# A change to a kernel

A Trainium2 kernel in raw Bass. Each change is traced through the code before it is run; then its result is given, and at the end why.

## The inputs

From the reference program:

~~~python
D_MODEL = 1024
BATCH = 1
SEQ = 1024
DEPTH = 1
DEC_BATCH = 8
DEC_SEQ = 16
PAST_LEN = 128
CHUNK = 64
MIX_WIDTH = D_MODEL
RMS_EPS = 1e-6
R_HEAD_DIM = 64
R_WIDTH = MIX_WIDTH // 2
R_HEADS = R_WIDTH // R_HEAD_DIM
R_DECAY_LORA = 64
R_AAA_LORA = 64
R_GATE_LORA = 160
P_RWKV = 3 * R_WIDTH + R_DECAY_LORA + R_AAA_LORA + R_GATE_LORA
R_SPLITS = (R_WIDTH, 2 * R_WIDTH, 3 * R_WIDTH, 3 * R_WIDTH + R_DECAY_LORA,
            3 * R_WIDTH + R_DECAY_LORA + R_AAA_LORA)
LN_X_EPS = 64e-5
L2_EPS = 1e-12
A_HEAD_DIM = 64
A_WIDTH = MIX_WIDTH - R_WIDTH
A_HEADS = A_WIDTH // A_HEAD_DIM
A_KV_HEADS = 2
A_GROUP = A_HEADS // A_KV_HEADS
A_KV_WIDTH = A_KV_HEADS * A_HEAD_DIM
A_SCALE = A_HEAD_DIM ** -0.5
WINDOW = 128
W_CHUNKS = WINDOW // CHUNK
BAND = (W_CHUNKS + 1) * CHUNK
P_TOTAL = P_RWKV + A_WIDTH + 2 * A_KV_WIDTH
PEER_HEADS = 8
PEER_QDIM = 256
PEER_HALF = PEER_QDIM // 2
N_KEYS = 128
N_EXPERTS = N_KEYS * N_KEYS
PEER_TOPK = 16
PEER_BLOCK = 256
~~~

The reference program's inputs, by name, type and shape:

~~~text
x_prompt: float32 [1, 1024, 1024]
x_sample: float32 [8, 16, 1024]
state_rwkv_shift: float32 [1, 8, 1, 1824]
state_rwkv_wkv: float32 [1, 8, 8, 64, 64]
cache_swa_k: float32 [1, 8, 128, 2, 64]
cache_swa_v: float32 [1, 8, 128, 2, 64]
norm_mix_g: float32 [1, 1024]
w_in: float32 [1, 1024, 2592]
rwkv_mu: float32 [1, 1824]
rwkv_w0: float32 [1, 512]
rwkv_w2: float32 [1, 64, 512]
rwkv_a0: float32 [1, 512]
rwkv_a2: float32 [1, 64, 512]
rwkv_g2: float32 [1, 160, 512]
rwkv_k_k: float32 [1, 512]
rwkv_k_a: float32 [1, 512]
rwkv_r_k: float32 [1, 8, 64]
rwkv_ln_w: float32 [1, 512]
rwkv_ln_b: float32 [1, 512]
attn_sinks: float32 [1, 8]
attn_out_g: float32 [1, 512]
w_out: float32 [1, 1024, 1024]
norm_ffn_g: float32 [1, 1024]
peer_w_q: float32 [1, 1024, 2048]
peer_key1: float32 [1, 128, 128]
peer_key2: float32 [1, 128, 128]
peer_down: float32 [1, 16384, 1024]
peer_up: float32 [1, 16384, 1024]
norm_final_g: float32 [1024]
~~~

## The kernel

This version passes the check below. Parts that the changes do not touch are left out, as marked.

~~~python
import math
from contextlib import ExitStack
import numpy as np
import concourse.bass as bass
from concourse import mybir
F32 = mybir.dt.float32
U32 = mybir.dt.uint32
ALU = mybir.AluOpType
ACT = mybir.ActivationFunctionType
AX = mybir.AxisListType
P = 128
D = 1024
SEQ = 1024
SAMPLES, STEPS = 8, 16
TOKENS = SEQ + SAMPLES * STEPS
TILES = TOKENS // P
PROMPT_TILES = SEQ // P
HEADS, HD = 8, 64
RW = HEADS * HD
LORA = 64
GLORA = 160
P_RWKV = 3 * RW + 2 * LORA + GLORA
Q0, K0, V0 = P_RWKV, P_RWKV + RW, P_RWKV + RW + 128
P_TOTAL = V0 + 128
KC = D // P
PAIRS = HEADS // 2
RMS_EPS = 1e-6
LN_EPS = 64e-5
L2_EPS = 1e-12
SCALE = HD ** -0.5
PGROUPS = 6
PG = P_TOTAL // PGROUPS
EXPERTS = 128 * 128
TOPK = 16
SLOTS = 8 * TOPK
TRI_I, TRI_X, TRI_S, IND, MASK2, MASKN, RC_COLS = 0, 128, 256, 384, 392, 648, 776
RKC, LNW, LNB, OUTG, SINK = 0, RW, 2 * RW, 3 * RW, 4 * RW
BC_COLS = 4 * RW + HEADS
NEG = -1e30
DVE_LINKS = 55
DVE_LINKS_SAMPLE = 58
ROUTE_LINKS = 43
END_LINKS = 5
class Signal:
    def __init__(self, ctx, nc, name, per=1, first=None):
        self.sem, self.per, self.first = ctx.enter_context(nc.semaphore(name)), per, first or per
    def due(self, t, k):
        return k if isinstance(t, int) and t == 0 else t * self.per + (self.first - self.per + k)
    def of(self, t):
        return self.first if isinstance(t, int) and t == 0 else self.per
class Link:
    def __init__(self, eng, ended, t):
        self.eng, self.ended, self.t, self.n = eng, ended, t, 0
    def __call__(self, ins):
        self.n += 1
        ins.then_inc(self.ended.sem, 1)
        self.eng.wait_ge(self.ended.sem, self.ended.due(self.t, self.n))
    def hold(self, ins, passed):
        self.n += 1
        ins.then_inc(self.ended.sem, 1)
        self.eng.wait_ge(self.ended.sem, self.ended.due(self.t, self.n)).then_inc(passed.sem, 1)
    def close(self):
        assert self.n == self.ended.of(self.t), (self.ended.sem, self.n, self.ended.of(self.t))
def row(vec):
    return vec.rearrange("(a n) -> a n", a=1)
def project(nc, A):
    with ExitStack() as ctx:
        def sb(name, shape, dt=F32):
            return ctx.enter_context(nc.sbuf_tensor("pj_" + name, shape, dt))
        def signal(name, per=1):
            return Signal(ctx, nc, name, per)
# ... lines 72 to 80 left out
        psT = ctx.enter_context(nc.psum_tensor("psT", [P, KC, P], F32))
        psP = ctx.enter_context(nc.psum_tensor("psP", [P, PGROUPS, 512], F32))
# ... lines 83 to 99 left out
        def _(sp):
            sp.dma_start(ident[:, :], A["ident"]).then_inc(const_loaded.sem, 16)
            sp.dma_start(gain[:, :], A["norm_mix_col"]).then_inc(const_loaded.sem, 16)
            def load(t, par, n):
                sp.wait_ge(squared.sem, t + 1)
                sp.wait_ge(transposed.sem, t + 1)
                sp.dma_start(x[:, par, :], A["x"][bass.ds(t * P, P), :]).then_inc(x_loaded[par].sem, 16)
            load(0, 0, 0)
            load(1, 1, 0)
# ... lines 109 to 120 left out
        def _(act):
# ... lines 122 to 125 left out
            def square(t, par, u):
                act.wait_ge(x_loaded[par].sem, 16 * u + 16)
                act.wait_ge(squared.sem, t + 2)
                act.activation(junk[:, :], x[:, par, :], ACT.Square,
                               accum_out=ssq[:, par:par + 1]).then_inc(squared.sem, 1)
                act.wait_ge(var_ready.sem, t + 1)
                act.activation(rstd[:, par:par + 1], ssq[:, par:par + 1], ACT.Sqrt).then_inc(std_ready.sem, 1)
            def evacuate(t, par, u):
                act.wait_ge(rstd_ready.sem, t + 1)
                act.wait_ge(stored[par].sem, 16 * u + 16)
                for g in range(0, PGROUPS, 2):
                    act.wait_ge(proj_done.sem, 12 + 6 * t + g + 1)
                    act.activation(pbuf[:, par, g * PG:(g + 1) * PG], psP[:, g, 0:PG], ACT.Copy,
                                   scale=rstd[:, par:par + 1]).then_inc(act_evac.sem, 1)
                act.wait_ge(act_evac.sem, 3 * t + 6)
                act.wait_ge(dve_evac.sem, 3 * t + 6)
                act.dma_start(out[bass.ds(P + t * P, P), :], pbuf[:, par, :]).then_inc(stored[par].sem, 16)
            square(0, 0, 0)
            with act.Fori(0, TILES // 2) as u:
# ... lines 145 to 150 left out
        def _(dve):
            dve.sem_inc(dve_evac.sem, 3)
            dve.wait_ge(const_loaded.sem, 32)
            def normalise(t, par, u):
                dve.wait_ge(squared.sem, t + 3)
                dve.tensor_scalar(ssq[:, par:par + 1], ssq[:, par:par + 1], 1.0 / D, RMS_EPS,
                                  ALU.mult, ALU.add).then_inc(var_ready.sem, 1)
                dve.wait_ge(transposed.sem, t + 3)
                dve.wait_ge(proj_done.sem, 6 * t + 6)
                for k in range(0, KC, 4):
                    dve.tensor_tensor(hT[:, par, k:k + 4, :], psT[:, k:k + 4, :],
                                      gain[:, k:k + 4].unsqueeze(2).to_broadcast([P, 4, P]),
                                      ALU.mult).then_inc(hT_ready.sem, 1)
                dve.wait_ge(std_ready.sem, t + 1)
                dve.reciprocal(rstd[:, par:par + 1], rstd[:, par:par + 1]).then_inc(rstd_ready.sem, 1)
            def evacuate(t, par, u):
                dve.wait_ge(rstd_ready.sem, t + 1)
                dve.wait_ge(stored[par].sem, 16 * u + 16)
                for g in range(1, PGROUPS, 2):
                    dve.wait_ge(proj_done.sem, 12 + 6 * t + g + 1)
                    dve.tensor_scalar(pbuf[:, par, g * PG:(g + 1) * PG], psP[:, g, 0:PG],
                                      rstd[:, par:par + 1], None, ALU.mult).then_inc(dve_evac.sem, 1)
            normalise(0, 0, 0)
            with dve.Fori(0, TILES // 2) as u:
# ... lines 175 to 182 left out
        def _(pe):
# ... lines 184 to 186 left out
            def transposes(t, par, u, first=False):
                pe.wait_ge(x_loaded[par].sem, 16 * u + 16)
                if not first:
                    pe.wait_ge(hT_ready.sem, 2 * t)
                for k in range(KC):
                    last = pe.transpose(psT[:, k, :], x[:, par, k * P:(k + 1) * P], ident[:, :])
                last.then_inc(transposed.sem, 1)
            def products(t, par, u):
                pe.wait_ge(hT_ready.sem, 2 * t + 2)
                for g in range(PGROUPS):
                    pe.wait_ge((dve_evac if g % 2 else act_evac).sem, 3 * t + g // 2 + 1)
                    for k in range(KC):
                        last = pe.matmul(psP[:, g, 0:PG], hT[:, par, k, :], w[:, k, g * PG:(g + 1) * PG],
                                         start=k == 0, stop=k == KC - 1)
                    last.then_inc(proj_done.sem, 1)
# ... lines 202 to 208 left out
            products(TILES - 1, 0, TILES // 2)
CAND = [(0, 1, 16), (1, 1, 8), (2, 1, 5), (3, 1, 4), (4, 1, 3), (5, 3, 2), (8, 8, 1)]
NCAND = sum(n * m for _, n, m in CAND)
RING = 6
GROUP = 2
GROUPS = SLOTS // GROUP
DIAGS = 4
WRING = 2
MARKS = 56
ON_VECTOR = [s for s in range(SLOTS) if s % RING == 5]
ON_PE = [s for s in range(SLOTS) if s % RING != 5]
class Experts:
    def __init__(self, group, last=None):
        self.group, self.last, self.done = group, last, 0
    def upto(self, mark):
        while self.group and self.done < min(GROUPS, GROUPS * mark // MARKS):
            self.group(self.done)
            self.done += 1
    def finish(self):
        self.upto(MARKS)
        if self.last:
            self.last()
def mix_and_route(nc, A):
    with ExitStack() as ctx:
        def sb(name, shape, dt=F32):
            return ctx.enter_context(nc.sbuf_tensor("mx_" + name, shape, dt))
        def flag(name, per=1, first=None):
            return Signal(ctx, nc, name, per, first)
        ident = sb("ident", [P, P])
# ... lines 238 to 256 left out
        work = sb("work", [P, RW])
# ... lines 258 to 260 left out
        fac = sb("fac", [P, 4, RW])
        bk = sb("bk", [P, 2, RW])
        arT = sb("arT", [P, PAIRS, 2 * P])
        bT = sb("bT", [P, PAIRS, P])
        kT = sb("kT", [P, PAIRS, P])
        pqb = sb("pqb", [P, 2, PAIRS, 2 * P])
        pqk = sb("pqk", [P, 2, PAIRS, 2 * P])
        y = sb("y", [P, RW])
        G = sb("G", [P, 4, PAIRS, P])
        H = sb("H", [P, 4, PAIRS, P])
        S = sb("S", [P, PAIRS, P])
        ast = sb("ast", [P, 8, HEADS])
        x2 = sb("x2", [P, D])
        tn = sb("tn", [P, D])
        best = sb("best", [P, 8, TOPK])
        gate = sb("gate", [P, 8, TOPK])
        expert = sb("expert", [P, SLOTS], U32)
        stat = sb("stat", [P, 4])
        def part(buf, at, shape):
            names = "abcd"[:len(buf.shape) - 1]
            flat = buf[tuple([slice(None)] * len(buf.shape))]
            if len(buf.shape) > 2:
                flat = flat.rearrange(f"p {' '.join(names)} -> p ({' '.join(names)})")
            n = math.prod(shape)
            flat = flat[:, at:at + n]
            if len(shape) == 2:
                flat = flat.rearrange("p (a b) -> p a b", b=shape[1])
            if len(shape) == 3:
                flat = flat.rearrange("p (a b c) -> p a b c", b=shape[1], c=shape[2])
            return flat
        pw, pwT = part(ex, 0, (2, HEADS, P)), part(fac, 0, (2, HEADS, P))
        X = part(p_cur, 0, (HEADS, P))
        rpT = part(p_cur, HEADS * P, (PAIRS, P))
        mu = part(pqb, 0, (P_RWKV,))
# ... lines 295 to 311 left out
        ps = ctx.enter_context(nc.psum_tensor("mx_ps", [P, 8, 512], F32))
        bank = lambda n: ps[:, n, :]
        banks = lambda n, m: ps[:, n:n + m, :].rearrange("p b n -> p (b n)")
        v_of = lambda h: xs[:, 2 * RW + h * HD:2 * RW + (h + 1) * HD]
        GB = (0, 1, 4, 5)
# ... lines 317 to 399 left out
        route_link = flag("route_dve_link", ROUTE_LINKS)
        passed = flag("dve_passed")
        handed = flag("handed")
        row_in = [flag(f"row_in{r}", 16 * len(range(r, SLOTS, RING))) for r in range(RING)]
        row_free = flag("row_free")
        dotted = flag("dotted", SLOTS)
        gelued = flag("gelued", GROUPS)
        coefs = flag("coefs", GROUPS)
        diags = flag("diags", len(ON_PE))
        pe_used = flag("pe_used", len(ON_PE))
        dve_used = flag("dve_used", len(ON_VECTOR))
# ... lines 411 to 416 left out
        def mix_sync(sp, t, m, src):
            sample = m["sample"]
            sp.wait_ge(tile_end.sem, tile_end.due(t, 4))
            sp.dma_start(p_cur[:, :], proj[bass.ds(P + src, P), :]).then_inc(p_in.sem, 16)
            sp.dma_start(xs[:, :], proj[bass.ds(P - 1 + src, P), 0:P_RWKV]).then_inc(prev_in.sem, 16)
            for dst, name in ((mu, "mu"), (w0a0[:, 0, :], "w0"), (w0a0[:, 1, :], "a0"), (kkc, "k_k"), (kac, "k_a")):
                sp.dma_start(dst, row(A[name]).to_broadcast([P, A[name].shape[0]])).then_inc(vec_in.sem, 16)
            if sample:
                sp.wait_ge(prev_in.sem, prev_in.due(t, 16))
                sp.dma_start(xs[0:P:STEPS, :], A["state_shift"]).then_inc(prev_fix.sem, 16)
                for b in range(SAMPLES):
                    sp.dma_start(m["kv"][:, b, 0:P], A["cache_k"][b]).then_inc(kv_in2.sem, 16)
                    sp.dma_start(m["kv"][:, b, P:2 * P], A["cache_v"][b]).then_inc(kv_in2.sem, 16)
                sp.dma_start(m["kv"][:, SAMPLES, :], proj[bass.ds(P + src, P), K0:P_TOTAL]).then_inc(kv_in.sem, 16)
                sp.dma_start(m["amask"][:, :], A["mask_sample"]).then_inc(mask_in.sem, 16)
                for n in range(SAMPLES):
# ... lines 433 to 443 left out
            else:
                sp.dma_start(m["kv"][:, :, :], proj[bass.ds(src, 2 * P), K0:P_TOTAL]
                             .rearrange("(n p) c -> p n c", p=P)).then_inc(kv_in.sem, 16)
                sp.dma_start(m["amask"][:, :], A["mask_prompt"][bass.ds(src, P), :]).then_inc(mask_in.sem, 16)
        def mix_scalar(act, t, m, slots):
            sample, nk = m["sample"], m["nk"]
# ... lines 450 to 467 left out
            act.wait_ge(lora_out.sem, lora_out.due(t, 2))
            act.activation(gate_r[:, :], bank(3), ACT.Copy).then_inc(gate_ready.sem, 1)
            slots.upto(5)
            act.wait_ge(cum_done.sem, cum_done.due(t, 1))
            act.activation(ex[:, 1, :], bank(4), ACT.Exp).then_inc(exps_ready.sem, 1)
            act.activation(ex[:, 2, :], bank(5), ACT.Exp, scale=-1.0).then_inc(exps_ready.sem, 1)
            act.activation(ex[:, 0, :], bank(5), ACT.Exp).then_inc(exps_ready.sem, 1)
            act.activation(ex[:, 3, :], bank(0), ACT.Exp).then_inc(exps_ready.sem, 1)
            act.activation(pc[:, :, :], blocks(ps[:, 1, 0:32], 8), ACT.Exp).then_inc(exps_ready.sem, 1)
            slots.upto(7)
            for n, dst in enumerate((arT[:, :, 0:P], arT[:, :, P:2 * P], bT[:, :, :], kT[:, :, :])):
                act.wait_ge(facT_out.sem, facT_out.due(t, n + 1))
                act.activation(dst, blocks(bank(2 + n), P), ACT.Copy).then_inc(facT_ready.sem, 1)
            for o in range(2):
                act.activation(X[:, 4 * o:4 * o + 4, 0:HD],
                               fac[:, 0, :].rearrange("p (q o c) -> p o q c", o=2, c=HD)[:, o], ACT.Copy)
            slots.upto(11)
            act.wait_ge(w0_out.sem, w0_out.due(t, 1))
            act.activation(X[:, :, HD:P], blocks(bank(4), HD), ACT.Copy).then_inc(x0_ready.sem, 1)
            for i in range(4):
                slots.upto(12 + i)
# ... lines 489 to 496 left out
            act.wait_ge(y0_out.sem, y0_out.due(t, 1))
            act.activation(y[:, :], bank(3), ACT.Copy).then_inc(y0_ready.sem, 1)
            for n in range(m["maps"]):
                slots.upto(18 + n)
# ... lines 501 to 513 left out
            act.activation(qT[:, :, :], blocks(bank(1), P), ACT.Copy)
            act.activation(m["keyT"], banks(m["kt_bank"], 3)[:, 0:nk * P], ACT.Copy).then_inc(qkT_ready.sem, 1)
            for h in range(HEADS):
                d = h % m["deep"]
                slots.upto(29 + h)
                act.wait_ge(max_ready.sem, max_ready.due(t, h + 1))
                act.activation(m["sc"][d], m["sc"][d], ACT.Exp, bias=ast[:, 2, h:h + 1],
                               scale=SCALE, accum_out=ast[:, 3, h:h + 1]).then_inc(pr_ready.sem, 1)
                act.wait_ge(prT_out.sem, prT_out.due(t, h + 1))
                act.activation(m["prT"][d], banks(m["prT_bank"][d], m["sc_banks"])[:, 0:nk * P],
                               ACT.Copy).then_inc(prT_ready.sem, 1)
            slots.upto(37)
            act.wait_ge(sink_in.sem, sink_in.due(t, 1))
# ... lines 527 to 530 left out
        def mix_vector(dve, t, m, slots):
            link = Link(dve, dve_link, t)
            sample, nk = m["sample"], m["nk"]
            B = lambda c, n: bc[:, c:c + n]
# ... lines 535 to 549 left out
            link(dve.tensor_tensor(work[:, :], kk[:, :], kk[:, :], ALU.mult))
            dve.tensor_reduce(small[:, 0, :], h3(work[:, :]), AX.X, ALU.add).then_inc(kk_ss.sem, 1)
            slots.upto(3)
            dve.wait_ge(lora_out.sem, lora_out.due(t, 1))
# ... lines 554 to 614 left out
            def state_map(n):
                dve.wait_ge(gh_out.sem, gh_out.due(t, n + 1))
                b = m["column"](n)
                for o in range(2):
                    s = slice(o * HD, (o + 1) * HD)
                    for q in range(PAIRS):
                        ins = dve.scalar_tensor_tensor(out=G[s, n % 4, q, s], in0=ident2[s, :],
                                                       scalar=pc[s, q, b:b + 1],
                                                       in1=ps[s, GB[n % 4], q * HD:(q + 1) * HD],
                                                       op0=ALU.mult, op1=ALU.add)
                ins.then_inc(g_ready.sem, 1)
            def next_state(n):
                dve.wait_ge(st_out.sem, st_out.due(t, n + 1))
                dve.wait_ge(h_ready.sem, h_ready.due(t, n + 1))
                if sample and n:
                    dve.wait_ge(s_stored.sem, 32 * n)
                dve.tensor_tensor(m["S_next"][:, :, :], blocks(bank(2 + n % 2), P), H[:, n % 4, :, :], ALU.add)\
                   .then_inc(s_ready.sem, 1)
# ... lines 633 to 690 left out
        def mix_tensor(pe, t, m, slots):
# ... lines 692 to 701 left out
            pe.matmul(bank(1), loraT[:, 0:P], w2a2[:, 0:RW], start=True, stop=True)
            pe.matmul(bank(2), loraT[:, 0:P], w2a2[:, RW:], start=True, stop=True).then_inc(lora_out.sem, 1)
            pe.matmul(bank(3), loraT[:, P:2 * P], g2a[:, :], start=True, stop=False)
            pe.matmul(bank(3), loraT[0:GLORA - P, 2 * P:3 * P], g2b[:, :], start=False, stop=True)\
# ... lines 706 to 724 left out
            pe.wait_ge(facT_ready.sem, facT_ready.due(t, 4))
            def products(left, o, first, done):
                for q in range(PAIRS):
                    last = pe.matmul(ps[:, first + q // 2, (q % 2) * 256:(q % 2) * 256 + 256],
                                     left[half(o), q, :], arT[half(o), q, :], start=True, stop=True)
                last.then_inc(done.sem, 1)
            products(bT, 0, 0, pb_out)
            products(bT, 1, 2, pb_out)
# ... lines 733 to 802 left out
            def state_product(n):
                for q in range(PAIRS):
                    last = pe.matmul(ps[:, 2 + n % 2, q * P:(q + 1) * P], G[:, n % 4, q, :], S[:, q, :],
                                     start=True, stop=True)
                last.then_inc(st_out.sem, 1)
# ... lines 808 to 844 left out
            def scores(h):
                g = h // 4
                if h >= m["deep"]:
                    pe.wait_ge(max_ready.sem, max_ready.due(t, h + 1 - m["deep"]))
                for n in range(0, nk, 4):
                    w = min(4, nk - n) * P
                    last = pe.matmul(ps[:, m["sc_bank"][h % m["deep"]] + n // 4, 0:w], qT[half(g), h % 4, :],
                                     m["keyT"][half(g), n * P:n * P + w], start=True, stop=True)
                last.then_inc(sc_out.sem, 1)
# ... lines 854 to 875 left out
        def w_block(n):
            return A["w_out"][n * P:(n + 1) * P, :] if n < KC else A["w_q"][n - KC]
        def route_sync(sp, t, xrow):
            sp.wait_ge(cat_ready.sem, cat_ready.due(t, 1))
            sp.dma_start(x2[:, :], A["x"][bass.ds(xrow, P), :]).then_inc(x_in.sem, 16)
            sp.dma_start(gain, row(A["norm_ffn"]).to_broadcast([P, D])).then_inc(gain_in.sem, 16)
            for n in range(24):
                if n >= WRING:
                    sp.wait_ge(w_used.sem, w_used.due(t, n - WRING + 1))
                sp.dma_start(wring[:, n % WRING, :], w_block(n)).then_inc(w_loaded[n % WRING].sem, 16)
        def route_scalar(act, t, slots):
            blocks = lambda ap: ap.rearrange("p (a n) -> p a n", n=P)
            slots.upto(39)
            act.wait_ge(mT_out.sem, mT_out.due(t, 1))
            act.activation(aT, blocks(banks(0, 2)), ACT.Copy).then_inc(mT_ready.sem, 1)
            slots.upto(42)
            act.wait_ge(ssq_ready.sem, ssq_ready.due(t, 1))
            act.activation(stat[:, 1:2], stat[:, 1:2], ACT.Sqrt).then_inc(std_ready.sem, 1)
            slots.upto(43)
            act.wait_ge(tT_out.sem, tT_out.due(t, 1))
            act.activation(aT, blocks(banks(0, 2)), ACT.Copy).then_inc(tT_ready.sem, 1)
            for g in range(4):
                slots.upto(44 + g)
                act.wait_ge(q_out.sem, q_out.due(t, g + 1))
                act.activation(s12[:, 4 * g:4 * g + 4, :], blocks(bank(2 + g)), ACT.Copy).then_inc(q_ready.sem, 1)
            slots.upto(48)
            for g in range(4):
                act.wait_ge(sco_out.sem, sco_out.due(t, g + 1))
                act.activation(s12[:, 4 * g:4 * g + 4, :], blocks(bank(g)), ACT.Copy).then_inc(sco_ready.sem, 1)
            slots.upto(55)
            act.wait_ge(smax_in.sem, smax_in.due(t, 1))
# ... lines 907 to 909 left out
            def weights(n):
                pe.wait_ge(w_loaded[n % WRING].sem, w_loaded[n % WRING].due(t, 16 * (n // WRING + 1)))
                return wring[:, n % WRING, :]
# ... lines 913 to 1037 left out
            link(dve.tensor_tensor(gate[:, :, :], gate[:, :, :],
                                   gsum[:, 1, :].unsqueeze(2).to_broadcast([P, 8, TOPK]), ALU.mult))
            link.close()
        none = Experts(None)
        with ExitStack() as own:
            def sb1(name, shape):
                return own.enter_context(nc.sbuf_tensor("st_" + name, shape, F32))
            NK = SAMPLES + 1
# ... lines 1046 to 1056 left out
            def _(sp):
# ... lines 1058 to 1067 left out
                for dst, src in loads:
                    sp.dma_start(dst, src).then_inc(consts.sem, 16)
                sp.wait_ge(consts.sem, 16 * len(loads))
                sp.sem_inc(tile_end.sem, 1)
                copies = ((A["shift_prompt"], proj[P + SEQ - 1:P + SEQ, 0:P_RWKV]),
# ... lines 1073 to 1079 left out
                for dst, src in copies:
                    sp.dma_start(dst, src).then_inc(consts.sem, 16)
                mix_sync(sp, 0, m, SEQ)
                sp.wait_ge(s_stored.sem, 32 * SAMPLES)
                sp.wait_ge(consts.sem, 16 * (len(loads) + len(copies)))
            @block.scalar
            def _(act):
                act.sem_inc(tile_end.sem, 1)
                mix_scalar(act, 0, m, none)
            @block.vector
            def _(dve):
                for z in (S[:, :, :], m["S_next"][:, :, :], w2a2[0:LORA, RW:], w2a2[LORA:P, 0:RW], G[:, :, :, :]):
                    dve.memset(z, 0.0)
                dve.memset(H[:, :, :, :], 0.0).then_inc(passed.sem, 1)
                dve.wait_ge(passed.sem, 1)
                dve.sem_inc(tile_end.sem, 1)
                mix_vector(dve, 0, m, none)
            @block.tensor
            def _(pe):
                pe.sem_inc(tile_end.sem, 1)
                mix_tensor(pe, 0, m, none)
        with ExitStack() as own:
            def sb2(name, shape, dt=F32):
                return own.enter_context(nc.sbuf_tensor("ex_" + name, shape, dt))
# ... lines 1104 to 1115 left out
            ge = sb2("ge", [P, SLOTS])
            coef = sb2("coef", [P, SLOTS])
            diag = sb2("diag", [P, DIAGS, P])
            rows = sb2("rows", [P, RING, 2 * D])
            def experts_gpsimd(pool, t):
                pool.wait_ge(handed.sem, handed.due(t, 1)).then_inc(row_free.sem, 1)
                for s in range(SLOTS):
                    if s >= RING:
                        used = dve_used if s in ON_VECTOR else pe_used
                        n = (ON_VECTOR if s in ON_VECTOR else ON_PE).index(s - RING)
                        credit = 1 if s in ON_VECTOR else DIAGS
                        pool.wait_ge(used.sem, used.due(t, n + 1 + credit)).then_inc(row_free.sem, 1)
                    pool.indirect_dma_start(rows[:, s % RING, :], None, A["experts"],
                                            bass.IndirectOffsetOnAxis(expert_c[:, s:s + 1], 0))\
                        .then_inc(row_in[s % RING].sem, 16)
            def experts_scalar(act, t):
                def diagonals(g):
                    act.wait_ge(coefs.sem, coefs.due(t, g + 1))
                    for s in range(g * GROUP, (g + 1) * GROUP):
                        if s in ON_PE:
                            n = ON_PE.index(s)
                            act.wait_ge(pe_used.sem, pe_used.due(t, n + 1))
                            act.activation(diag[:, n % DIAGS, :], ident[:, :], ACT.Copy, scale=coef[:, s:s + 1])\
                               .then_inc(diags.sem, 1)
                def group(g):
                    c = slice(g * GROUP, (g + 1) * GROUP)
                    act.wait_ge(dotted.sem, dotted.due(t, (g + 1) * GROUP))
                    act.activation(ge[:, c], u[:, c], ACT.Gelu).then_inc(gelued.sem, 1)
                    if g:
                        diagonals(g - 1)
                def last():
                    diagonals(GROUPS - 1)
                    act.wait_ge(ssq2_ready.sem, ssq2_ready.due(t, 1))
                    act.activation(stat[:, 3:4], stat[:, 3:4], ACT.Sqrt).then_inc(std2_ready.sem, 1)
                return Experts(group, last)
            def experts_tensor(pe, t):
                def add(g):
                    for s in range(g * GROUP, (g + 1) * GROUP):
                        if s in ON_PE:
                            n = ON_PE.index(s)
                            pe.wait_ge(diags.sem, diags.due(t, n + 1))
                            for c in range(2):
                                last = pe.matmul(bank(6 + c), diag[:, n % DIAGS, :],
                                                 rows[:, s % RING, D + c * 512:D + (c + 1) * 512],
                                                 start=n == 0, stop=n == len(ON_PE) - 1)
                            last.then_inc(pe_used.sem, 1)
                def group(g):
                    if g:
                        add(g - 1)
                return Experts(group, lambda: add(GROUPS - 1))
            def experts_vector(dve, t):
                dve.wait_ge(y_stored.sem, y_stored.due(t, 16))
                dve.tensor_copy(gate_c[:, :], gate[:, :, :].rearrange("p h k -> p (h k)"))
                dve.tensor_copy(expert_c[:, :], expert[:, :]).then_inc(handed.sem, 1)
                dve.tensor_copy(tnc[:, :], tn[:, :])
                dve.tensor_copy(x2c[:, :], x2[:, :]).then_inc(end_link.sem, 1)
                dve.wait_ge(end_link.sem, end_link.due(t, 1))
                def coefficients(g):
                    c = slice(g * GROUP, (g + 1) * GROUP)
                    dve.wait_ge(gelued.sem, gelued.due(t, g + 1))
                    dve.tensor_tensor(coef[:, c], ge[:, c], gate_c[:, c], ALU.mult).then_inc(coefs.sem, 1)
                    for s in range(g * GROUP, (g + 1) * GROUP):
                        if s in ON_VECTOR:
                            dve.wait_ge(coefs.sem, coefs.due(t, g + 1))
                            dve.wait_ge(dve_used.sem, dve_used.due(t, ON_VECTOR.index(s) + 1))
                            dve.scalar_tensor_tensor(out=x2c[:, :], in0=rows[:, s % RING, D:2 * D],
                                                     scalar=coef[:, s:s + 1], in1=x2c[:, :],
                                                     op0=ALU.mult, op1=ALU.add).then_inc(dve_used.sem, 1)
                def group(g):
                    for s in range(g * GROUP, (g + 1) * GROUP):
                        r = s % RING
                        dve.wait_ge(row_in[r].sem, row_in[r].due(t, 16 * (s // RING + 1)))
                        dve.tensor_tensor_reduce(out=rows[:, r, 0:D], in0=rows[:, r, 0:D], in1=tnc[:, :],
                                                 scale=1.0, scalar=0.0, op0=ALU.mult, op1=ALU.add,
                                                 accum_out=u[:, s:s + 1]).then_inc(dotted.sem, 1)
                    if g:
                        coefficients(g - 1)
                def last():
                    coefficients(GROUPS - 1)
                    link = Link(dve, end_link, t)
                    link.n = 1
                    dve.wait_ge(dve_used.sem, dve_used.due(t, len(ON_VECTOR) + 1))
                    dve.wait_ge(pe_used.sem, pe_used.due(t, len(ON_PE) + DIAGS))
                    link(dve.tensor_tensor(x2c[:, :], x2c[:, :], banks(6, 2), ALU.add))
                    link(dve.tensor_tensor_reduce(out=tnc[:, :], in0=x2c[:, :], in1=x2c[:, :], scale=1.0, scalar=0.0,
                                                  op0=ALU.mult, op1=ALU.add, accum_out=stat[:, 2:3]))
                    dve.tensor_scalar(stat[:, 3:4], stat[:, 2:3], 1.0 / D, RMS_EPS, ALU.mult, ALU.add)\
                       .then_inc(ssq2_ready.sem, 1)
                    dve.wait_ge(std2_ready.sem, std2_ready.due(t, 1))
                    link(dve.reciprocal(stat[:, 3:4], stat[:, 3:4]))
                    link(dve.scalar_tensor_tensor(out=tnc[:, :], in0=x2c[:, :], scalar=stat[:, 3:4], in1=gain_f[:, :],
                                                  op0=ALU.mult, op1=ALU.mult))
                    dve.sem_inc(y_ready.sem, 1)
                    link.close()
                return Experts(group, last)
            def store_y(sp, t):
                sp.wait_ge(y_ready.sem, y_ready.due(t, 1))
                sp.dma_start(A["y"][bass.ds(t * P, P), :], tnc[:, :]).then_inc(y_stored.sem, 16)
            block = own.enter_context(nc.Block())
            T = PROMPT_TILES
# ... lines 1216 to 1235 left out
            @block.gpsimd
            def _(pool):
                with pool.Fori(0, T + 1) as t:
                    experts_gpsimd(pool, t)
            @block.scalar
            def _(act):
                route_scalar(act, 0, none)
                act.sem_inc(tile_end.sem, 1)
                with act.Fori(0, T) as t:
                    slots = experts_scalar(act, t)
                    mix_scalar(act, t + 1, m, slots)
                    route_scalar(act, t + 1, slots)
                    slots.finish()
                    act.wait_ge(std2_ready.sem, std2_ready.due(t, 1))
                    act.sem_inc(tile_end.sem, 1)
                experts_scalar(act, T).finish()
# ... lines 1252 to 1266 left out
            def _(pe):
                pe.sem_inc(pe_used.sem, DIAGS)
                route_tensor(pe, 0, none)
                pe.sem_inc(tile_end.sem, 1)
                with pe.Fori(0, T) as t:
                    slots = experts_tensor(pe, t)
                    mix_tensor(pe, t + 1, m, slots)
                    route_tensor(pe, t + 1, slots)
                    slots.finish()
                    pe.wait_ge(pe_used.sem, pe_used.due(t, len(ON_PE) + DIAGS))
                    pe.sem_inc(tile_end.sem, 1)
                experts_tensor(pe, T).finish()
def build(nc, A):
    A["proj"] = nc.dram_tensor("proj_rows", (P + TOKENS, P_TOTAL), F32, kind="Internal").ap()
    project(nc, A)
    mix_and_route(nc, A)
def shape_constants():
    i = np.arange(P)
    tok, col = i[:, None], i[None, :]
    rc = np.zeros((2, P, RC_COLS), np.float32)
    decay = np.float32(-math.exp(-0.5))
    for v, c in enumerate((32, STEPS)):
        same = tok // c == col // c
        rc[v, :, TRI_I:TRI_I + P] = decay * (same & (tok <= col))
        rc[v, :, TRI_X:TRI_X + P] = decay * (same & (tok < col))
        rc[v, :, TRI_S:TRI_S + P] = decay * (same & (tok > col))
        rc[v, :, IND:IND + P // c] = decay * (tok // c == np.arange(P // c)[None, :])
        rc[v, :, MASK2:MASK2 + P] = same & (tok < col)
        rc[v, :, MASK2 + P:MASK2 + 2 * P] = same & (tok <= col)
        rc[v, :, MASKN:MASKN + P] = same & (tok > col)
    rowm = np.stack([(i // STEPS) % 2 == 0, (i // STEPS) % 2 == 1], 1).astype(np.float32)
    colm = np.broadcast_to(rowm.T[None], (P, 2, P)).astype(np.float32)
    key = np.arange(2 * P)[None, :] - P
    mp = np.zeros((PROMPT_TILES, P, 2 * P), np.float32)
    for t in range(PROMPT_TILES):
        qc, kc = (t * P + tok) // 64, (t * P + key) // 64
        mp[t] = np.where((kc >= qc - 2) & (kc <= qc) & (kc >= 0), 0, NEG)
    cached = np.arange(SAMPLES * P)[None, :] // P == tok // STEPS
    new = col // STEPS == tok // STEPS
    ms = np.where(np.concatenate([cached, new], 1), 0, NEG).astype(np.float32)
    return {
        "ident": np.eye(P, dtype=np.float32),
        "ident2": np.concatenate([np.eye(HD, dtype=np.float32)] * 2, 0),
        "rc": rc, "rowm": rowm, "colm": np.ascontiguousarray(colm),
        "mask_prompt": mp.reshape(-1, 2 * P), "mask_sample": ms,
        "iota": np.arange(NCAND, dtype=np.float32),
    }
OUTPUTS = {
# ... lines 1315 to 1318 left out
def kernel(**inputs):
# ... lines 1320 to 1326 left out
    arrays = {
# ... lines 1328 to 1338 left out
        "cache_k": a["cache_swa_k"][0].reshape(SAMPLES, P, 128),
        "cache_v": a["cache_swa_v"][0].reshape(SAMPLES, P, 128),
        "key1T": np.ascontiguousarray(a["peer_key1"][0].T), "key2T": np.ascontiguousarray(a["peer_key2"][0].T),
        "experts": np.concatenate([a["peer_down"][0], a["peer_up"][0]], 1),
    }
    arrays.update(shape_constants())
    nc = bacc.Bacc("TRN2", target_bir_lowering=False, num_devices=1)
    A = {name: nc.dram_tensor(name, x.shape, F32, kind="ExternalInput").ap() for name, x in arrays.items()}
    A.update({name: nc.dram_tensor(name, shape, F32, kind="ExternalOutput").ap() for name, shape in OUTPUTS.items()})
# ... lines 1348 to 1357 left out
~~~

## The check

Each version is built for the chip and then run in the instruction-level simulator with its race detector on. The run must end, and the outputs must be finite and agree with the reference within bounds. A version can fail by a data race, a semaphore race, a deadlock, NaN or inf, wrong values, a read of memory that it has not written, or a refusal by the build. The simulator fills memory that was never written with NaN and refuses most reads of bytes that still belong to an earlier tile. The race detector takes semaphore waits and drains, with what follows from them, as order. Queue order serves between TensorE's matmuls and transposes, except in the row-tile case below; on another engine it does not order a compute instruction's write after an earlier compute instruction's read, whatever the distance. It also counts as data races, when nothing orders them, two engines on one PSUM bank and 32-partition quadrant, reads included; two matmuls from different row tiles of one tiling mode into one bank and quadrant; and two Pool instructions in which different Q7 cores both read or both write the same 16 partitions, the cores being counted from each operand's start partition. A wait on an engine's compute instruction covers its earlier compute instructions. Most reads of SBUF or PSUM bytes last written under another tensor's name are refused, padding included.

## Change 1, to the kernel above

~~~diff
--- before.py
+++ after.py
@@ -209,25 +209,26 @@
             products(TILES - 1, 0, TILES // 2)
 CAND = [(0, 1, 16), (1, 1, 8), (2, 1, 5), (3, 1, 4), (4, 1, 3), (5, 3, 2), (8, 8, 1)]
 NCAND = sum(n * m for _, n, m in CAND)
-RING = 6
-GROUP = 2
-GROUPS = SLOTS // GROUP
-DIAGS = 4
+DOWN_RING, UP_RING = 6, 8
+UP_LAG = 2
+DIAGS = 8
 WRING = 2
 MARKS = 56
-ON_VECTOR = [s for s in range(SLOTS) if s % RING == 5]
-ON_PE = [s for s in range(SLOTS) if s % RING != 5]
+ON_VECTOR = [s for s in range(SLOTS) if s % 6 == 5]
+ON_PE = [s for s in range(SLOTS) if s % 6 != 5]
 class Experts:
-    def __init__(self, group, last=None):
-        self.group, self.last, self.done = group, last, 0
+    def __init__(self, *work, last=None):
+        self.work, self.last, self.done = work, last, [0] * len(work)
     def upto(self, mark):
-        while self.group and self.done < min(GROUPS, GROUPS * mark // MARKS):
-            self.group(self.done)
-            self.done += 1
+        for n, (run, lag) in enumerate(self.work):
+            end = SLOTS * max(0, mark - lag) // MARKS
+            if end > self.done[n]:
+                run(range(self.done[n], end))
+                self.done[n] = end
     def finish(self):
-        self.upto(MARKS)
-        if self.last:
-            self.last()
+        for n, (run, _) in enumerate(self.work):
+            run(range(self.done[n], SLOTS))
+        self.last()
 def mix_and_route(nc, A):
     with ExitStack() as ctx:
         def sb(name, shape, dt=F32):
@@ -261,8 +262,7 @@
         fac = sb("fac", [P, 4, RW])
         bk = sb("bk", [P, 2, RW])
         arT = sb("arT", [P, PAIRS, 2 * P])
-        bT = sb("bT", [P, PAIRS, P])
-        kT = sb("kT", [P, PAIRS, P])
+        bkT = sb("bkT", [P, 2, PAIRS, P])
         pqb = sb("pqb", [P, 2, PAIRS, 2 * P])
         pqk = sb("pqk", [P, 2, PAIRS, 2 * P])
         y = sb("y", [P, RW])
@@ -270,8 +270,6 @@
         H = sb("H", [P, 4, PAIRS, P])
         S = sb("S", [P, PAIRS, P])
         ast = sb("ast", [P, 8, HEADS])
-        x2 = sb("x2", [P, D])
-        tn = sb("tn", [P, D])
         best = sb("best", [P, 8, TOPK])
         gate = sb("gate", [P, 8, TOPK])
         expert = sb("expert", [P, SLOTS], U32)
@@ -288,6 +286,8 @@
             if len(shape) == 3:
                 flat = flat.rearrange("p (a b c) -> p a b c", b=shape[1], c=shape[2])
             return flat
+        bT, kT = bkT[:, 0, :, :], bkT[:, 1, :, :]
+        x2, tn = part(bkT, 0, (D,)), part(bk, 0, (D,))
         pw, pwT = part(ex, 0, (2, HEADS, P)), part(fac, 0, (2, HEADS, P))
         X = part(p_cur, 0, (HEADS, P))
         rpT = part(p_cur, HEADS * P, (PAIRS, P))
@@ -400,11 +400,12 @@
         route_link = flag("route_dve_link", ROUTE_LINKS)
         passed = flag("dve_passed")
         handed = flag("handed")
-        row_in = [flag(f"row_in{r}", 16 * len(range(r, SLOTS, RING))) for r in range(RING)]
+        down_in = [flag(f"down_in{r}", 16 * len(range(r, SLOTS, DOWN_RING))) for r in range(DOWN_RING)]
+        up_in = [flag(f"up_in{r}", 16 * len(range(r, SLOTS, UP_RING))) for r in range(UP_RING)]
         row_free = flag("row_free")
         dotted = flag("dotted", SLOTS)
-        gelued = flag("gelued", GROUPS)
-        coefs = flag("coefs", GROUPS)
+        gelued = flag("gelued", SLOTS)
+        coefs = flag("coefs", SLOTS)
         diags = flag("diags", len(ON_PE))
         pe_used = flag("pe_used", len(ON_PE))
         dve_used = flag("dve_used", len(ON_VECTOR))
@@ -475,7 +476,7 @@
             act.activation(ex[:, 3, :], bank(0), ACT.Exp).then_inc(exps_ready.sem, 1)
             act.activation(pc[:, :, :], blocks(ps[:, 1, 0:32], 8), ACT.Exp).then_inc(exps_ready.sem, 1)
             slots.upto(7)
-            for n, dst in enumerate((arT[:, :, 0:P], arT[:, :, P:2 * P], bT[:, :, :], kT[:, :, :])):
+            for n, dst in enumerate((arT[:, :, 0:P], arT[:, :, P:2 * P], bT, kT)):
                 act.wait_ge(facT_out.sem, facT_out.due(t, n + 1))
                 act.activation(dst, blocks(bank(2 + n), P), ACT.Copy).then_inc(facT_ready.sem, 1)
             for o in range(2):
@@ -1038,7 +1039,7 @@
             link(dve.tensor_tensor(gate[:, :, :], gate[:, :, :],
                                    gsum[:, 1, :].unsqueeze(2).to_broadcast([P, 8, TOPK]), ALU.mult))
             link.close()
-        none = Experts(None)
+        none = Experts()
         with ExitStack() as own:
             def sb1(name, shape):
                 return own.enter_context(nc.sbuf_tensor("st_" + name, shape, F32))
@@ -1116,53 +1117,61 @@
             ge = sb2("ge", [P, SLOTS])
             coef = sb2("coef", [P, SLOTS])
             diag = sb2("diag", [P, DIAGS, P])
-            rows = sb2("rows", [P, RING, 2 * D])
+            down = sb2("down_rows", [P, DOWN_RING, D])
+            up = sb2("up_rows", [P, UP_RING, D])
             def experts_gpsimd(pool, t):
+                def gather(dst, table, s, arrived):
+                    pool.indirect_dma_start(dst, None, table, bass.IndirectOffsetOnAxis(expert_c[:, s:s + 1], 0))\
+                        .then_inc(arrived.sem, 16)
                 pool.wait_ge(handed.sem, handed.due(t, 1)).then_inc(row_free.sem, 1)
-                for s in range(SLOTS):
-                    if s >= RING:
-                        used = dve_used if s in ON_VECTOR else pe_used
-                        n = (ON_VECTOR if s in ON_VECTOR else ON_PE).index(s - RING)
-                        credit = 1 if s in ON_VECTOR else DIAGS
-                        pool.wait_ge(used.sem, used.due(t, n + 1 + credit)).then_inc(row_free.sem, 1)
-                    pool.indirect_dma_start(rows[:, s % RING, :], None, A["experts"],
-                                            bass.IndirectOffsetOnAxis(expert_c[:, s:s + 1], 0))\
-                        .then_inc(row_in[s % RING].sem, 16)
+                for s in range(SLOTS + UP_LAG):
+                    if s < SLOTS:
+                        if s >= DOWN_RING:
+                            pool.wait_ge(dotted.sem, dotted.due(t, s - DOWN_RING + 1)).then_inc(row_free.sem, 1)
+                        gather(down[:, s % DOWN_RING, :], A["down"], s, down_in[s % DOWN_RING])
+                    v = s - UP_LAG
+                    if v >= 0:
+                        if v >= UP_RING:
+                            old = v - UP_RING
+                            if old in ON_VECTOR:
+                                pool.wait_ge(dve_used.sem, dve_used.due(t, ON_VECTOR.index(old) + 1 + 1))\
+                                    .then_inc(row_free.sem, 1)
+                            else:
+                                pool.wait_ge(pe_used.sem, pe_used.due(t, ON_PE.index(old) + 1 + DIAGS))\
+                                    .then_inc(row_free.sem, 1)
+                        gather(up[:, v % UP_RING, :], A["up"], v, up_in[v % UP_RING])
             def experts_scalar(act, t):
-                def diagonals(g):
-                    act.wait_ge(coefs.sem, coefs.due(t, g + 1))
-                    for s in range(g * GROUP, (g + 1) * GROUP):
+                def coefficients(slots):
+                    for s in slots:
+                        act.wait_ge(dotted.sem, dotted.due(t, s + 1))
+                        act.activation(ge[:, s:s + 1], u[:, s:s + 1], ACT.Gelu).then_inc(gelued.sem, 1)
+                    for s in slots:
+                        act.wait_ge(gelued.sem, gelued.due(t, s + 1))
+                        act.activation(coef[:, s:s + 1], ge[:, s:s + 1], ACT.Copy, scale=gate_c[:, s:s + 1])\
+                           .then_inc(coefs.sem, 1)
+                    for s in slots:
                         if s in ON_PE:
                             n = ON_PE.index(s)
+                            act.wait_ge(coefs.sem, coefs.due(t, s + 1))
                             act.wait_ge(pe_used.sem, pe_used.due(t, n + 1))
                             act.activation(diag[:, n % DIAGS, :], ident[:, :], ACT.Copy, scale=coef[:, s:s + 1])\
                                .then_inc(diags.sem, 1)
-                def group(g):
-                    c = slice(g * GROUP, (g + 1) * GROUP)
-                    act.wait_ge(dotted.sem, dotted.due(t, (g + 1) * GROUP))
-                    act.activation(ge[:, c], u[:, c], ACT.Gelu).then_inc(gelued.sem, 1)
-                    if g:
-                        diagonals(g - 1)
                 def last():
-                    diagonals(GROUPS - 1)
                     act.wait_ge(ssq2_ready.sem, ssq2_ready.due(t, 1))
                     act.activation(stat[:, 3:4], stat[:, 3:4], ACT.Sqrt).then_inc(std2_ready.sem, 1)
-                return Experts(group, last)
+                return Experts((coefficients, 1), last=last)
             def experts_tensor(pe, t):
-                def add(g):
-                    for s in range(g * GROUP, (g + 1) * GROUP):
+                def add(slots):
+                    for s in slots:
                         if s in ON_PE:
-                            n = ON_PE.index(s)
+                            n, r = ON_PE.index(s), s % UP_RING
+                            pe.wait_ge(up_in[r].sem, up_in[r].due(t, 16 * (s // UP_RING + 1)))
                             pe.wait_ge(diags.sem, diags.due(t, n + 1))
                             for c in range(2):
-                                last = pe.matmul(bank(6 + c), diag[:, n % DIAGS, :],
-                                                 rows[:, s % RING, D + c * 512:D + (c + 1) * 512],
+                                last = pe.matmul(bank(6 + c), diag[:, n % DIAGS, :], up[:, r, c * 512:(c + 1) * 512],
                                                  start=n == 0, stop=n == len(ON_PE) - 1)
                             last.then_inc(pe_used.sem, 1)
-                def group(g):
-                    if g:
-                        add(g - 1)
-                return Experts(group, lambda: add(GROUPS - 1))
+                return Experts((add, 2), last=lambda: None)
             def experts_vector(dve, t):
                 dve.wait_ge(y_stored.sem, y_stored.due(t, 16))
                 dve.tensor_copy(gate_c[:, :], gate[:, :, :].rearrange("p h k -> p (h k)"))
@@ -1170,28 +1179,24 @@
                 dve.tensor_copy(tnc[:, :], tn[:, :])
                 dve.tensor_copy(x2c[:, :], x2[:, :]).then_inc(end_link.sem, 1)
                 dve.wait_ge(end_link.sem, end_link.due(t, 1))
-                def coefficients(g):
-                    c = slice(g * GROUP, (g + 1) * GROUP)
-                    dve.wait_ge(gelued.sem, gelued.due(t, g + 1))
-                    dve.tensor_tensor(coef[:, c], ge[:, c], gate_c[:, c], ALU.mult).then_inc(coefs.sem, 1)
-                    for s in range(g * GROUP, (g + 1) * GROUP):
-                        if s in ON_VECTOR:
-                            dve.wait_ge(coefs.sem, coefs.due(t, g + 1))
-                            dve.wait_ge(dve_used.sem, dve_used.due(t, ON_VECTOR.index(s) + 1))
-                            dve.scalar_tensor_tensor(out=x2c[:, :], in0=rows[:, s % RING, D:2 * D],
-                                                     scalar=coef[:, s:s + 1], in1=x2c[:, :],
-                                                     op0=ALU.mult, op1=ALU.add).then_inc(dve_used.sem, 1)
-                def group(g):
-                    for s in range(g * GROUP, (g + 1) * GROUP):
-                        r = s % RING
-                        dve.wait_ge(row_in[r].sem, row_in[r].due(t, 16 * (s // RING + 1)))
-                        dve.tensor_tensor_reduce(out=rows[:, r, 0:D], in0=rows[:, r, 0:D], in1=tnc[:, :],
+                def dots(slots):
+                    for s in slots:
+                        r = s % DOWN_RING
+                        dve.wait_ge(down_in[r].sem, down_in[r].due(t, 16 * (s // DOWN_RING + 1)))
+                        dve.tensor_tensor_reduce(out=down[:, r, :], in0=down[:, r, :], in1=tnc[:, :],
                                                  scale=1.0, scalar=0.0, op0=ALU.mult, op1=ALU.add,
                                                  accum_out=u[:, s:s + 1]).then_inc(dotted.sem, 1)
-                    if g:
-                        coefficients(g - 1)
+                def add(slots):
+                    for s in slots:
+                        if s in ON_VECTOR:
+                            n, r = ON_VECTOR.index(s), s % UP_RING
+                            dve.wait_ge(up_in[r].sem, up_in[r].due(t, 16 * (s // UP_RING + 1)))
+                            dve.wait_ge(coefs.sem, coefs.due(t, s + 1))
+                            dve.wait_ge(dve_used.sem, dve_used.due(t, n + 1))
+                            dve.scalar_tensor_tensor(out=x2c[:, :], in0=up[:, r, :], scalar=coef[:, s:s + 1],
+                                                     in1=x2c[:, :], op0=ALU.mult, op1=ALU.add)\
+                               .then_inc(dve_used.sem, 1)
                 def last():
-                    coefficients(GROUPS - 1)
                     link = Link(dve, end_link, t)
                     link.n = 1
                     dve.wait_ge(dve_used.sem, dve_used.due(t, len(ON_VECTOR) + 1))
@@ -1207,7 +1212,7 @@
                                                   op0=ALU.mult, op1=ALU.mult))
                     dve.sem_inc(y_ready.sem, 1)
                     link.close()
-                return Experts(group, last)
+                return Experts((dots, 0), (add, 2), last=last)
             def store_y(sp, t):
                 sp.wait_ge(y_ready.sem, y_ready.due(t, 1))
                 sp.dma_start(A["y"][bass.ds(t * P, P), :], tnc[:, :]).then_inc(y_stored.sem, 16)
@@ -1339,7 +1344,7 @@
         "cache_k": a["cache_swa_k"][0].reshape(SAMPLES, P, 128),
         "cache_v": a["cache_swa_v"][0].reshape(SAMPLES, P, 128),
         "key1T": np.ascontiguousarray(a["peer_key1"][0].T), "key2T": np.ascontiguousarray(a["peer_key2"][0].T),
-        "experts": np.concatenate([a["peer_down"][0], a["peer_up"][0]], 1),
+        "down": a["peer_down"][0], "up": a["peer_up"][0],
     }
     arrays.update(shape_constants())
     nc = bacc.Bacc("TRN2", target_bir_lowering=False, num_devices=1)
~~~

### Trace

1. Hunks in order.
- Constants: `DOWN_RING, UP_RING = 6, 8`, `UP_LAG = 2`, `DIAGS` goes 4 to 8. ON_VECTOR (21 slots) and ON_PE (107) keep their contents.
- `Experts` now holds several (run, lag) pairs, and each `run` takes a whole range of slots per mark.
- `bT` and `kT` become halves of `bkT`. `x2` becomes a view of `bkT`, and `tn` a view of `bk`.
- Flags: 6 `row_in` become 6 `down_in` plus 8 `up_in`. `gelued` and `coefs` now count 128 per tile.
- mix_scalar writes `bT, kT` as APs. `none = Experts()`.
- `rows` is split into `down` and `up`. Pool gathers down rows, with up rows two slots behind.
- ACT now does gelu, coefficient and diagonal. PE reads `up`. DVE has `dots` (lag 0) and `add` (lag 2).
- The DRAM table is split into `down` and `up`.

2. Are shapes and views legal? `bkT` is [P, 2, 4, 128], 1024 fp32, and flattens through "p a b c"; `bk` is [P, 2, 512], also 1024. `bT` has dims [P, 4, 128], so `left[half(o), q, :]` still fits. `none.upto` loops over an empty tuple, and no printed line calls `none.finish()`. These hold.

3. Can tile t+1 overwrite `x2` or `tn` too soon? The DVE copies `tn` to `tnc` and `x2` to `x2c`, then runs `dve.wait_ge(end_link.sem, end_link.due(t, 1))`, which covers the earlier copies. ACT writes `bT` only after `facT_out` of t+1. The writers of `fac` and `bk` are in left-out lines, so that link stays open but looks plausible. The `x2` DMA waits on `cat_ready`, whose increment is also unprinted.

4. Space in bytes per partition: `rows` 49152 becomes 24576 + 32768 = 57344 (+8192), `diag` +2048, `x2` and `tn` -8192. The net is +2048. The total cannot be formed.

5. Ring credits. `pe_used` starts at DIAGS = 8. ACT's wait for n+1 means n-7 adds are done, so diag slot n-8 is free. Pool's wait `ON_PE.index(old) + 1 + DIAGS` means the add of `old` is done. For DVE, `index + 1 + 1` fits one initial credit, though that increment is in left-out lines. At a tile boundary, `last()` waits for `len(ON_PE) + DIAGS` and `len(ON_VECTOR) + 1` before the next `handed`, so old diag and up slots are free.

6. DMA semaphores. `down_in[r]` has one DMA in flight, because gather s waits `dotted.due(t, s - 5)`. `up_in[r]` has one, because gather v waits for the use of v-8. No mixed increments arise.

7. Dependency chain of the Pool queue, in program order. Iteration s issues down(s), then up(s-2), which waits for the use of slot s-10. So down(s) is issued only after iteration s-1 has passed its wait for the use of slot s-11. Dot s therefore needs slot s-11 to be fully used. First trips: iterations 0 to 9 need no up credit; iteration 10 has v = 8, old = 0.

8. ACT order inside one call of `coefficients(slots)`: the first loop waits `dotted.due(t, s + 1)` for every s of the range, and only then does the second loop produce the first `coefs`. So the range must not need a dot that depends on a coefficient of the same range. By step 7, dot s needs slot s-11, so a range of 12 or more slots closes a cycle. How long can ranges be?

9. A middle trip: `slots.upto(7)` then `slots.upto(11)`. With lag 1 the ends are 128*6//56 = 13 and 128*10//56 = 22, so the range is 13..21. Dot 21 needs slot 10 used, which precedes 13. ACT is free there.
`upto(39)` then `upto(42)`: 128*38//56 = 86 and 128*41//56 = 93, slots 86..92, seven slots, also fine.

10. Near the end, route_scalar prints `slots.upto(48)`, four score copies with no mark between them, then `slots.upto(55)`. Mark 48: 128*47//56 = 107 (6016/56 = 107.4). Mark 55: 128*54//56 = 123 (6912/56 = 123.4). The range is 107..122, 16 slots, beyond the limit of step 8.

11. By hand, with all slots below 107 used. Pool iteration 116 has v = 114 and old = 106, so it passes. Iteration 117 issues down(117), whose ring slot was freed by dot 111, then has v = 115 and old = 107. 107 % 6 = 5, so it waits on `dve_used` for slot 107.
The DVE add of 107 waits `coefs.due(t, 108)`. ACT gives that increment only in its second loop, after the gelu loop has met `dotted.due(t, 123)`.
The gelu loop passes at most s = 107..117 and cannot get past s = 118, where it waits for 119 dots. Dot 118 waits on `down_in[4]` for down(118), which Pool issues only in iteration 118. Pool is held in iteration 117.

12. Can another engine break the cycle? Only `coefficients` on ACT increments `coefs`, and only the DVE `add` increments `dve_used` for slot 107. Pool cannot reach down(118) past its own wait. More DVE or PE progress does not help, since both lack the coefficient. The old code gathered whole rows and worked in groups of two, with diagonals one group behind, so ACT never asked for 16 dots at once. The cycle is closed whatever the DVE marks are, and it occurs at t = 0.

13. Could DVE block itself earlier? At a mark it runs dots before adds, so a wide jump in its marks could do the same; those marks are in left-out lines and need no decision.

14. Ranking: the ACT, Pool and DVE cycle at slots 107 to 118 is certain on every schedule, and printed lines decide it. The space growth and the aliasing of `x2` and `tn` are only possible concerns. The forecast is a hang during the first pass of the expert loop.

Verdict before the run: it deadlocks (chance of passing: 3 in 100).

### Result

The version deadlocked.

~~~text
DeadlockException: Deadlock detected!
simulate(): machine quiescent with 15 timeline(s) still parked — deadlock:
  Core 0: PE waits for ACT, ACT waits for DVE, DVE waits for PE.
  The program has branches, so an instruction said to be still to come may never run.
  Core 0: PE is stuck at I-8213 (Matmult, kernel.py:1171): diags (Sem221) is 11 and must be >= 12. ACT I-3656 (Activation, kernel.py:1157) adds 1 on each pass of its loop, and ACT is stuck in that loop at I-3839; 213 more instructions would add to it.
  Core 0: ACT is stuck at I-3839 (Activation, kernel.py:1147): dotted (Sem218) is 20 and must be >= 21. DVE I-10061 (ISA, kernel.py:1186) adds 1 on each pass of its loop, and DVE is stuck in that loop at I-6383; 255 more instructions would add to it.
  Core 0: DVE is stuck at I-6383 (TensorTensor, kernel.py:594): pk_out (Sem142) is 2 and must be >= 3. PE I-8230 (Matmult, kernel.py:729) would add 1, but comes 11 instructions after I-8213, where PE is stuck; 1 more instruction would add to it.
  Core 0: SP is stuck at I-9975 (FusedRegOps, just before kernel.py:881): cat_ready (Sem179) is 1 and must be >= 2. DVE I-6964 (Tenso
~~~

## Trying a fix

The message, cut at SP, shows a cycle that step 9 passed as fine. PE waits for `diags` 12, slot 13 (`ON_PE[11]`). ACT has 11 and stands in the gelu loop at slot 20, inside range 13..21 of `slots.upto(11)`. DVE has given 20 dots, 128*9//56, and waits for `pk_out` 3, which PE gives 11 instructions later. PE likely stands at mark 9, whose adds end at 16. The change's three loops over a whole range make slot 13's diagonal wait for dot 21; the old code went group by group. Step 10's range 107..122 is the same slip, and DVE's dots before adds and `finish` can repeat it. Walking every jump mark by mark inside `Experts` mends all of them and keeps the lags.

~~~diff
--- before.py
+++ after.py
@@ -219,14 +219,15 @@
 class Experts:
     def __init__(self, *work, last=None):
-        self.work, self.last, self.done = work, last, [0] * len(work)
+        self.work, self.last, self.done, self.mark = work, last, [0] * len(work), 0
     def upto(self, mark):
-        for n, (run, lag) in enumerate(self.work):
-            end = SLOTS * max(0, mark - lag) // MARKS
-            if end > self.done[n]:
-                run(range(self.done[n], end))
-                self.done[n] = end
+        while self.mark < mark:
+            self.mark += 1
+            for n, (run, lag) in enumerate(self.work):
+                end = min(SLOTS, SLOTS * max(0, self.mark - lag) // MARKS)
+                if end > self.done[n]:
+                    run(range(self.done[n], end))
+                    self.done[n] = end
     def finish(self):
-        for n, (run, _) in enumerate(self.work):
-            run(range(self.done[n], SLOTS))
+        self.upto(MARKS + max(lag for _, lag in self.work))
         self.last()
 def mix_and_route(nc, A):
~~~

At `upto(11)` ACT now takes 13..15, then 16..17, 18..19 and 20..21. The first piece needs 16 dots, and 20 exist, so PE gets its diagonals and can reach `pk_out`. No piece exceeds three slots, below the limit of step 8, including the former 107..122. `finish` reaches slot 128 through marks 57 and 58. Semaphore totals and space do not change. The remaining risk is a race around the aliased `x2` and `tn`, whose other accesses are partly unprinted. Chance of passing: 82 in 100.

The patched version passed the check.

The run confirms that the change, split mark by mark, ends with agreeing outputs; it was not run on a chip. This cures the fault: each wait stays, and results leave before later dots are needed. It gives up batches longer than three slots within a jump. The cause names PE's mark 9 as likely, resting on left-out lines. That the range 107..122, the DVE jumps or `finish` would hang too was not tested alone.

## Why change 1 failed

A batch of work must not hold back results that, through any engine, the next inputs of that same batch depend on. The rule comes from code and message: the path back to a dot runs through the other engines' main work as well as through the gather ring. Before the change, the group-by-group loop, with `diagonals(g - 1)` after each gelu, protected these lines. The waits are real semaphore waits, so a chip would hang too.

The trace in hindsight. The right outcome, by a cycle that the run never reached. Step 8 found the true flaw but counted only the gather ring as the path back to a dot.
Step 9 passes the failing range with "ACT is free there"; it was not. Its "also fine" for slots 86..92 likewise weighs only the gather ring.
Step 12's "it occurs at t = 0" and step 14's "certain on every schedule" do not hold for slots 107 to 118, since the run stopped long before them.
Step 13's unprinted DVE marks "need no decision", yet DVE's halt between two of them closed the real cycle.
The arithmetic of steps 10 and 11 holds and that later cycle looks real, but it was not run. The patched version lacks it: one mark gives at most 3 slots.
The trace also leaves out `experts_scalar(act, T).finish()`, which took slots 0..127 as one range, past the limit of step 8.
The space and aliasing doubts of steps 3 and 4 are settled for the simulator by the patched version, which keeps those lines.

To carry over. When interleaved work changes from small groups to one batch per jump between marks, take each jump on every engine and check that no result held back until the batch ends is needed, through the other engines' main work as well as the ring credits, for the batch's own inputs.
